# A change to a kernel

A Trainium2 kernel in raw Bass. Each change is traced through the code before it is run; then its result is given, and at the end why.

## The inputs

From the reference program:

~~~python
D_MODEL = 1024
BATCH = 1
SEQ = 512
DEPTH = 1
HEAD_DIM = 64
FOX_HEADS = 8
SB_HEADS = 4
POOL_GROUPS = 4
POOL_WINDOWS = (2, 4, 8, 16)
POOL_GROUP_DIM = 64
FOX_W = FOX_HEADS * HEAD_DIM
SB_W = SB_HEADS * HEAD_DIM
POOL_W = POOL_GROUPS * POOL_GROUP_DIM
D_MIX = FOX_W + POOL_W + SB_W
Q_BLOCK = 128
EPS = 1e-6
NEG = -1e30
IN_SPLITS = (
    FOX_W, FOX_W, FOX_W, FOX_W,
    FOX_HEADS,
    POOL_W, POOL_W,
    SB_W, SB_W, SB_W, SB_W,
)
D_IN = sum(IN_SPLITS)
DEPTH_2 = 2
N_A_LAYERS = DEPTH_2 // 2
N_B_LAYERS = DEPTH_2 - N_A_LAYERS
M_HEADS = 4
M_DV = D_MODEL // M_HEADS
M_DK = M_DV // 2
M_CHUNK = 64
GATE_CAP = 15.0
M_QK_W = M_HEADS * M_DK
M_V_W = M_HEADS * M_DV
M_IN_COLS = 2 * M_QK_W + 2 * M_V_W + 2 * M_HEADS
M_SPLITS = [M_QK_W, 2 * M_QK_W, 2 * M_QK_W + M_V_W, 2 * M_QK_W + 2 * M_V_W, 2 * M_QK_W + 2 * M_V_W + M_HEADS]
A_HEAD_DIM = 64
A_Q_HEADS = D_MODEL // A_HEAD_DIM
A_KV_HEADS = 4
A_GROUP = A_Q_HEADS // A_KV_HEADS
WINDOW = 128
PLE_DIM = 256
def setup_inputs(seed=0):
    out = dict(first_inputs(seed))
    for name, value in second_inputs(seed + 1).items():
        if name != "x":
            out[name + "_2"] = value
    return out
def setup_inputs(seed=0):
    import zlib
    import numpy as np
    out = dict(_drawn_inputs(seed))
    spreads = {}
    factors = {'norm_g': 4.388,
     'q_norm_g': 31.036,
     'k_norm_g': 26.308,
     'pool_scale': 22.882,
     'a_b_igate_2': 200.0,
     'a_head_norm_g_2': 200.0,
     'kv_b_2': 8.0,
     'b_b_q_2': 47.857,
     'b_sinks_2': 8.0,
     'b_b_o_2': 4.247,
     'ple_b_gate_2': 8.0,
     'a_b_fgate_2': 8.0}
    for name, (base, spread) in spreads.items():
        noise = np.random.default_rng([zlib.crc32(name.encode()), seed]).standard_normal(out[name].shape)
        drawn = base * np.exp(spread * noise) if base else spread * noise
        out[name] = __import__('jax').numpy.asarray(drawn.astype(out[name].dtype))
    for name, factor in factors.items():
        out[name] = (out[name] * factor).astype(out[name].dtype)
    return out
~~~

## The kernel

This version passes the check below. Parts that the changes do not touch are left out, as marked.

~~~python
from contextlib import ExitStack
import numpy as np
import concourse.bass as bass
from concourse import mybir
F32 = mybir.dt.float32
F32R = mybir.dt.float32r
I32 = mybir.dt.int32
BF16 = mybir.dt.bfloat16
ACT = mybir.ActivationFunctionType
ALU = mybir.AluOpType
P = 128
T = 512
NT = T // P
D = 1024
KD = D // P
D_FF = 4 * D
HALF_FF = D_FF // 2 // P
HD = 64
# ... lines 19 to 22 left out
PAD = POOL_WINDOWS[-1]
ROPE_DIM, ROPE_THETA = 16, 500000.0
ROPE_APART = 32
ALPHA = float((2 * 2) ** 0.25)
EPS, LN_EPS, CAP = 1e-6, 1e-5, 15.0
QK_SCALE = HD ** -0.5
NEG = -1e30
RAW_SLOTS, W_SLOTS = 2, 4
# ... lines 31 to 36 stand in the diff
PACKED_AT = {0: 0, 1: T, 3: T + 3 * P, 2: 2 * T}
PACKED = 2 * T + 2 * P
OUT1_ORDER = (0, 1, 2, 3, 6, 7, 4, 5)
_MLP = [("proj{0}a", 4, 0.25, "act"), ("up{0}a", 16, 1, "act"), ("down{0}a", 8, 2, "dve"), ("up{0}b", 16, 1, "act"),
        ("down{0}b", 8, 2, "dve"), ("proj{0}b", 4, 0.25, "act"), ("gate{0}", 8, 1, "dve")]
PHASES = [("qk1", 8, 1, "dve"), ("sbfg1", 11, 1, "act"), ("v1", 4, 1, "act"),
          ("late1", 6, 1, "act"), ("out1", 8, 1, "dve"),
# ... lines 44 to 50 stand in the diff
        self.first, self.tiles, self.per_tile, self.reader = first, tiles, per_tile, reader
        self.blocks = int(tiles * per_tile)
        self.last = first + self.blocks
        self.act_before, self.dve_before = act_before, dve_before
        self.before = act_before if reader == "act" else dve_before
        self.bank_read = {}
def plan():
    out, block, act, dve, held = {}, 0, 0, 0, {}
    for name, tiles, per_tile, reader in PHASES:
# ... lines 60 to 66 stand in the diff
        dve += tiles * (reader == "dve")
    return out, block
PLAN, N_BLOCKS = plan()
def constant_columns():
# ... lines 71 to 81 left out
    count = np.minimum(np.arange(PAD)[None, None, :] + 1.0, window[:, :, None])
# ... lines 83 to 103 left out
PARAM_WIDTHS = [("norm_g", 8), ("b_f", 1), ("q_norm_g", 1), ("k_norm_g", 1), ("pool_scale", 2), ("b_gates", 2),
                ("head_g", 8), ("b_rope", 10), ("sinks", Q_HEADS), ("b_o", 8),
                ("mix_g0", 8), ("mix_b0", 8), ("mlp_g0", 8), ("mlp_b0", 8), ("ple_b0", 8),
                ("mix_g1", 8), ("mix_b1", 8), ("mlp_g1", 8), ("mlp_b1", 8), ("ple_b1", 8), ("w_pool", 2 * P), ("b_v", 2 * P)]
PARAM_AT = {}
for _name, _width in PARAM_WIDTHS:
# ... lines 110 to 115 stand in the diff
        step(i, i)
    if full > 2:
        with eng.Fori(1, full) as g:
            for j in range(group):
                step(g * group + j, j)
    elif full == 2:
        for j in range(group):
            step(group + j, j)
    if full:
        for j in range(n - full * group):
            step(full * group + j, j)
def early(i, n):
    return isinstance(i, int) and i < n
def build(nc, x, weights, constants, params, positions, ple_in, out):
    with ExitStack() as ctx:
        def sb(name, shape, dt=F32, where=None):
            if where is None:
                return ctx.enter_context(nc.sbuf_tensor(name, shape, dt, side="right"))
            return where.enter_context(nc.sbuf_tensor(name, shape, dt, side="left"))
        def sem(name):
            return ctx.enter_context(nc.semaphore(name))
        X = sb("X", [P, KD, T])
        A_hi = sb("A_hi", [P, KD, T], F32R, ctx)
        A_lo = sb("A_lo", [P, KD, T], F32R, ctx)
        W_raw = sb("W_raw", [P, RAW_SLOTS, KD * P])
        W_hi = sb("W_hi", [P, W_SLOTS, KD * P], F32R, ctx)
        W_lo = sb("W_lo", [P, W_SLOTS, KD * P], F32R, ctx)
        CONST = sb("CONST", [P, CONSTANTS.shape[1]])
        PARAM = sb("PARAM", [P, N_PARAMS])
        SUM, SQSUM = sb("SUM", [P, T]), sb("SQSUM", [P, T])
        SQ = sb("SQ", [P, 2, T])
        MEAN = sb("MEAN", [P, T])
        COS, SIN = sb("COS", [P, T]), sb("SIN", [P, T])
        MIX = sb("MIX", [P, 2, T])
        SMALL = sb("SMALL", [P, 64])
# ... lines 151 to 158 left out
        with ExitStack() as part:
# ... lines 160 to 170 left out
            with ExitStack() as sub:
# ... lines 172 to 175 left out
                PR, PT = sb("PR", [P, 2, T], F32, sub), sb("PT", [P, 4, T], F32, sub)
# ... lines 177 to 186 left out
        with ExitStack() as part:
# ... lines 188 to 193 left out
            DEC = sb("DEC", [P, M_HEADS, PACKED], F32, part)
# ... lines 195 to 203 left out
            QK3 = sb("QK3", [P, 10, T], F32, part)
            V3 = sb("V3", [P, NT, 2, P], F32, part)
            RAWQ = sb("RAWQ", [P, 2, T], F32, part)
# ... lines 207 to 209 left out
            B_hi, B_lo = sb("B_hi", [P, KD, T], F32R, part), sb("B_lo", [P, KD, T], F32R, part)
# ... lines 211 to 220 left out
        PS = ctx.enter_context(nc.psum_tensor("PS", [P, 8, T], F32))
# ... lines 222 to 224 left out
        def param(name, i=0, rows=slice(None)):
            at = PARAM_AT[name][0]
            return PARAM[rows, at + i:at + i + 1]
# ... lines 228 to 232 left out
        w_hi, w_lo = sem("w_hi"), sem("w_lo")
        raw_hi, raw_lo = sem("raw_hi"), sem("raw_lo")
        block_done = sem("block_done")
        sums_read = {"act": sem("sums_read_act"), "dve": sem("sums_read_dve")}
        by_act, by_dve = sums_read["act"], sums_read["dve"]
        a_hi, a_lo = sem("a_hi"), sem("a_lo")
# ... lines 239 to 266 left out
        m_tanh, m_capped, m_soft, m_log_f, m_shifted, m_rows, m_cols_turned, m_cols = (
            sem("m_" + n) for n in ("tanh", "capped", "soft", "log_f", "shifted", "rows", "cols_turned", "cols"))
        m_spread, m_dec, m_scored, m_w, m_weighed, m_var, m_sd, m_normed, m_turned = (
            sem("m_" + n) for n in ("spread", "dec", "scored", "w", "weighed", "var", "sd", "normed", "turned"))
        m_scaled = sem("m_scaled")
        late_gates = sem("late_gates")
# ... lines 273 to 278 stand in the diff
                self.pairs, self.keys, self.column = pairs, keys, column
                self.scored = sem(name + "_scored")
# ... lines 281 to 287 left out
                self.read_by_dve = sem(name + "_read_by_dve")
# ... lines 289 to 292 left out
                self.shared = sem(name + "_shared")
                self.steps = per_pair * pairs
# ... lines 295 to 297 left out
            return 0, (i + 1) * P
        def swa_keys(i):
# ... lines 300 to 307 stand in the diff
        def fox_width(g):
            return sum(width for at, i, width in fox_blocks(g))
        FOX = Attention("fox", 4, 3, fox_keys, lambda i, h: 2 * i + h)
        SWA = Attention("swa", 8, NT, swa_keys, lambda i, h: NT * h + i)
        def window_columns(i):
            return slice(i % 2 * 2 * P + (P if i == 0 else 0), (i % 2 + 1) * 2 * P)
# ... lines 314 to 328 left out
        def packed(buffer, slot, j=None, skip=0, width=None):
# ... lines 330 to 347 left out
        class Own:
# ... lines 349 to 354 left out
            def wait(self):
                n = self.n
                if self.loop is not None:
                    n = self.start + (self.n - self.start) + self.loop * self.per
                self.eng.wait_ge(self.s, n)
# ... lines 360 to 365 left out
        A_STAGE = {n: i for i, n in enumerate(["norm", "mixed1", "x1", "mixed2", "ln0", "ln1", "ple0", "mixed3",
# ... lines 367 to 369 left out
        def _(sp):
            sp.dma_start(W_raw[:, 0, :], weights[0]).then_inc(w_in[0], 16)
            sp.dma_start(PARAM[:, 0:KD], params[:, 0:KD]).then_inc(g_in, 16)
            for part in range(X_PARTS):
                tiles = slice(part * KD // X_PARTS, (part + 1) * KD // X_PARTS)
                sp.dma_start(X[:, tiles, :], x[:, tiles, :]).then_inc(x_in[part], 16)
            sp.dma_start(W_raw[:, 1, :], weights[1]).then_inc(w_in[1], 16)
            sp.dma_start(CONST[:, 0:FIRST_CONSTANTS], constants[:, 0:FIRST_CONSTANTS]).then_inc(c_in, 16)
            sp.dma_start(PARAM[:, KD:], params[:, KD:]).then_inc(p_in, 16)
            def fetch(n, s):
                if early(n, RAW_SLOTS):
# ... lines 381 to 387 stand in the diff
            sp.wait_ge(half_embedded, 1)
            sp.dma_start(out[KD - 1][:, HALVES[0]], X[:, KD - 1, HALVES[0]]).then_inc(out_done, 16)
            sp.wait_ge(by_dve, PLAN["gate1"].before + KD)
            sp.dma_start(out[KD - 1][:, HALVES[1]], X[:, KD - 1, HALVES[1]]).then_inc(out_done, 16)
            sp.wait_ge(out_done, 16 * (KD + 1))
        @block.gpsimd
        def _(pool):
            def split(n, s, use):
                r = s % RAW_SLOTS
                pool.wait_ge(w_in[r], 16 * (use + 1))
                if not early(n, W_SLOTS):
                    pool.wait_ge(block_done, n - W_SLOTS + 1)
                pool.tensor_tensor(HOLD[:, 1 + s:2 + s], HOLD[:, 0:1], HOLD[:, 0:1], ALU.add)
                pool.tensor_scalar(W_hi[:, s, :], W_raw[:, r, :], 1.0, 1.0, ALU.mult, ALU.mult).then_inc(w_hi, 1)
                pool.wait_ge(w_hi, n + 1)
                pool.tensor_tensor(W_lo[:, s, :], W_raw[:, r, :], W_hi[:, s, :].bitcast(F32),
                                   ALU.subtract).then_inc(w_lo, 1)
# ... lines 405 to 409 left out
            with pool.Fori(1, N_BLOCKS // W_SLOTS) as g:
                for s in range(W_SLOTS):
                    split(g * W_SLOTS + s, s, g * uses + s // RAW_SLOTS)
            for n in range(N_BLOCKS // W_SLOTS * W_SLOTS, N_BLOCKS):
                split(n, n % W_SLOTS, n // RAW_SLOTS)
# ... lines 415 to 421 stand in the diff
                    if i in ph.bank_read:
                        reader, count = ph.bank_read[i]
                        pe.wait_ge(sums_read[reader], count)
                def low_products(k):
                    if k == 0 and apart:
                        pe.wait_ge(x1_lo, 1)
                    else:
                        pe.wait_ge(a_lo, ready_at + k + (0 if apart else 1))
                    moving = X1_lo[:] if k == 0 and apart else lo[:, k, :]
                    for i in range(WOVEN):
                        slot = (ph.first + i) % W_SLOTS
                        done = pe.matmul(PS[:, i, :], W_hi[:, slot, k * P:k * P + P], moving, start=False,
                                         stop=k == KD - 1)
                        if k == KD - 1:
                            done.then_inc(block_done, 1)
# ... lines 437 to 459 left out
                def tile_by_halves(j):
# ... lines 461 to 463 left out
                    for half, bank in zip(HALVES, HALF_BANKS):
                        for k in range(KD):
# ... lines 466 to 468 left out
                            done = pe.matmul(PS[:, bank, half], W_hi[:, slot, w], lo[:, k, half], start=False,
                                             stop=k == KD - 1)
                        done.then_inc(half_gated if half is HALVES[0] else block_done, 1)
                def tile(i, j):
# ... lines 473 to 484 left out
                    else:
                        pe.wait_ge(sums_read[ph.reader], ph.before + i - ACC + 1)
                    for b in range(per):
                        slot = (ph.first + j * per + b) % W_SLOTS
                        pe.wait_ge(w_lo, i * per + (ph.first + b + 1))
# ... lines 490 to 495 stand in the diff
                            first, last = at == 0, at == per * KD - 1
                            pe.matmul(PS[:, bank, :], W_hi[:, slot, w], hi[:, kk, :], start=first, stop=False)
                            pe.matmul(PS[:, bank, :], W_lo[:, slot, w], hi[:, kk, :], start=False, stop=False)
                            done = pe.matmul(PS[:, bank, :], W_hi[:, slot, w], lo[:, kk, :], start=False, stop=last)
                        done.then_inc(block_done, 1)
# ... lines 501 to 507 left out
            def value_product(phase, finished):
                ph, banks = PLAN[phase], VALUE_BANKS[phase]
                def multiply(b, t, k):
                    slot, tokens = (ph.first + b) % W_SLOTS, slice(t * P, t * P + P)
                    w = slice(k % 2 * T, k % 2 * T + T)
                    if k == 0 and banks[t] in ph.bank_read:
                        reader, count = ph.bank_read[banks[t]]
# ... lines 515 to 519 left out
                for b in range(ph.tiles - 1):
                    pe.wait_ge(w_lo, ph.first + b + 1)
                    for k in (2 * b, 2 * b + 1):
                        for t in range(NT):
                            done = multiply(b, t, k)
# ... lines 525 to 527 left out
                for t in range(NT):
                    for k in (2 * b, 2 * b + 1):
                        done = multiply(b, t, k)
                    done.then_inc(block_done if t == NT - 1 else finished, 1)
            def window_values(between):
                ph, banks = PLAN["v3"], VALUE_BANKS["v3"]
                def multiply(b, t, k):
# ... lines 535 to 537 left out
                    first, last = k == 0 and t % 2 == 0, k == KD - 1
# ... lines 539 to 572 left out
            def raw_product():
# ... lines 574 to 608 left out
                for i in range(1, ph.tiles):
# ... lines 610 to 613 left out
                    for k in range(KD):
# ... lines 615 to 618 left out
                        done = pe.matmul(PS[:, bank, :], W_lo[:, slot, w], R_hi[:, k, :], start=False, stop=k == KD - 1)
                        if i == 3 and k == 3:
                            spread_rstd(0)
                    done.then_inc(block_done, 1)
# ... lines 623 to 633 left out
                pe.matmul(bank, HEAD_MEAN_R[:], SQ_hi[:, i % 2, :], start=True, stop=False)
                pe.matmul(bank, HEAD_MEAN_R[:], SQ_lo[:, i % 2, :], start=False, stop=True).then_inc(qk_ms, 1)
# ... lines 636 to 641 stand in the diff
                    mm = pe.transpose(PS[:, share_bank(S, p), i * P:i * P + P], wide[:, i * P:i * P + P], const("ident"))
                mm.then_inc(S.spread, 1)
            def weigh_step(S, p, i, values, moving):
                keys_from, width = S.keys(i)
# ... lines 646 to 651 left out
            def forgetting_attention():
                def scores(g):
                    p = g // 3
                    if g >= 2:
                        pe.wait_ge(FOX.exped, 2 * (g - 1))
                    elif g == 1:
                        pe.wait_ge(by_act, PLAN["v1"].before + 2)
                    for at, i, width in fox_blocks(g):
                        for h in range(2):
                            half = slice(h * HD, h * HD + HD)
                            pe.matmul(PS[:, score_bank(g, h), at:at + width], QK[half, p, i * P:i * P + P],
                                      QK[half, p + 4, 0:width], start=at == 0, stop=False, skip_group_check=True)
                    for at, i, width in fox_blocks(g):
                        for h in range(2):
                            half = slice(h * HD, h * HD + HD)
                            pe.matmul(PS[:, score_bank(g, h), at:at + width], ONE_B[half, :], NEG_C[half, 2 * p + h, 0:width],
                                      start=False, stop=False, skip_group_check=True)
                    for at, i, width in fox_blocks(g):
                        for h in range(2):
                            mm = pe.matmul(PS[:, score_bank(g, h), at + width - P:at + width], IDENT_B[:], FOX_MASK_B[:],
                                           start=False, stop=True, skip_group_check=True)
                    mm.then_inc(FOX.scored, 1)
# ... lines 674 to 710 left out
                spread_inverse(FOX, FOX.pairs - 1)
                late_tile(1, 2, range(2, KD))
            def window_attention():
                def scores(g):
# ... lines 715 to 726 stand in the diff
                    for i in (2 * c, 2 * c + 1):
                        first, width = swa_keys(i)
                        for h in range(2):
                            half = slice(h * HD, h * HD + HD)
                            mm = pe.matmul(PS[:, score_bank(g, h), window_columns(i)], QK3[half, p + 2, i * P:i * P + P],
                                           QK3[half, p // 4, first:first + width], start=False, stop=True,
                                           skip_group_check=True)
                    mm.then_inc(SWA.scored, 1)
                def copied(v):
                    pe.wait_ge(SWA.read_by_dve if v % 2 else SWA.read_by_act, v // 2 + 1)
                def transposes(v):
# ... lines 738 to 740 left out
                    else:
                        pe.wait_ge(by_dve, PLAN["v3"].before + v + 1)
# ... lines 743 to 745 left out
                def weigh(v):
                    p, i = v // NT, v % NT
                    copied(v)
                    if i == 0 and p:
                        pe.wait_ge(mix_ready, 3 * KD + p)
# ... lines 751 to 770 stand in the diff
            def pool_product(c):
                pe.wait_ge(pooled, c + 1)
                at = PARAM_AT["w_pool"][0] + c * P
                pe.matmul(PS[:, 7 - c, :], PARAM[:, at:at + P], POOLED[:, c, :], start=True, stop=True).then_inc(pool_done, 1)
            def late_tile(i, bank, tiles=range(KD)):
                ph = PLAN["late1"]
                slot = (ph.first + i) % W_SLOTS
                pe.wait_ge(w_lo, ph.first + i + 1)
                for k in tiles:
# ... lines 780 to 782 left out
                    done = pe.matmul(PS[:, bank, :], W_hi[:, slot, w], A_lo[:, k, :], start=False, stop=k == KD - 1)
                if tiles[-1] == KD - 1:
                    done.then_inc(block_done, 1)
            def turn_late_values(i):
                pe.wait_ge(by_act, PLAN["late1"].before + 1 + i)
# ... lines 788 to 790 left out
            def stick_breaking():
                def scores(c):
                    if c == 0:
                        pe.wait_ge(mix_ready, KD + FOX_HEADS // 2)
                    for j in range(NT):
                        if c == 0 and j == 2:
                            pe.wait_ge(by_act, late + 2)
                        for h in (2 * c, 2 * c + 1):
                            half = slice(h % 2 * HD, h % 2 * HD + HD)
                            mm = pe.matmul(packed_scores(h, j), SBK[half, c, j * P:j * P + P], SBQ[half, c, j * P:T],
                                           start=j != 3, stop=True, skip_group_check=True)
                    for j in range(NT):
                        for h in (2 * c, 2 * c + 1):
                            mm = pe.matmul(packed_scores(h, j)[:, 0:P], IDENT_B[:], BEFORE_B[:], start=False, stop=True,
                                           skip_group_check=True)
                    mm.then_inc(sb_scored, 1)
                def sums(h):
                    def add(part, j):
# ... lines 809 to 879 left out
                def scores(h):
                    if h >= 2:
                        pe.wait_ge(m_w, h)
                    for j in (1, 3, 2, 0):
                        if h == 0 and j == 0:
                            pe.wait_ge(by_act, PLAN["out2"].act_before)
                        mm = pe.matmul(memory_scores(h, j), MQK[:, 2 * h + 1, j * P:j * P + P], MQK[:, 2 * h, j * P:T],
                                       start=j != 3, stop=True, skip_group_check=True)
                    mm.then_inc(m_scored, 1)
# ... lines 889 to 919 left out
            def layer_stats(n):
# ... lines 921 to 931 left out
                spread_columns(MEAN_AT, 4).then_inc(mean_ready, 1)
                project(l, half, 2, 1)
# ... lines 934 to 942 stand in the diff
                ph = PLAN[f"proj{l}" + half]
                slot, bank = ph.first % W_SLOTS, PROJECTION_BANKS[i]
                if k == 0:
                    if i == 0:
                        pe.wait_ge(p_lo, l + 1)
                        pe.wait_ge(w_lo, ph.first + 1)
                    if bank in ph.bank_read:
                        reader, count = ph.bank_read[bank]
                        pe.wait_ge(sums_read[reader], count)
# ... lines 952 to 955 left out
                if k == 1:
                    mm.then_inc(block_done if i == ph.tiles - 1 else proj_part, 1)
# ... lines 958 to 985 left out
            pe.wait_ge(by_act, PLAN["o2"].before + KD - 1)
# ... lines 987 to 989 left out
            from_a("out2", "mixed2", woven=True,
                   between=lambda k: [turn_memory(f) for f in between_tiles.get(k, ())])
            layer_stats(0)
            mlp(0)
# ... lines 994 to 1000 stand in the diff
        @block.scalar
        def _(act):
            own = Own(act, act_own)
            held, tables = [0], [8]
            def sums(phase, step):
                ph = PLAN[phase]
                def tile(i, j):
                    act.wait_ge(block_done, (i + 1) * int(ph.per_tile) + ph.first)
                    step(i, PS[:, j % ACC, :], ph.before + i)
                grouped(act, ph.tiles, tile, ACC)
            def split(source, k, stage, ready, at):
                act.wait_ge(ready, at)
                act.activation(A_hi[:, k, :], source, ACT.Copy).then_inc(a_hi, 1)
# ... lines 1014 to 1101 left out
            def widen(S, p):
                order = "p (i h) -> p i h" if S is FOX else "p (h i) -> p i h"
# ... lines 1104 to 1109 left out
            def forgetting_attention():
                def exponent(g, h):
# ... lines 1112 to 1114 left out
                    for first, i, width in fox_blocks(g):
                        at = FOX.column(i, h)
                        last = act.activation(PR[:, h, first:first + width], PS[:, score_bank(g, h), first:first + width],
                                              ACT.Exp, bias=SMALL[:, at:at + 1],
                                              accum_out=sum_columns(g // 3)[:, at:at + 1])
                    last.then_inc(FOX.exped, 1)
# ... lines 1121 to 1134 left out
                widen(FOX, FOX.pairs - 1)
            def window_attention():
# ... lines 1137 to 1142 stand in the diff
                    act.wait_ge(SWA.maxed, v // 2 + 1)
                    if v >= 4:
                        act.wait_ge(SWA.turned, v - 3)
                    act.activation(PR3[:, v % 4, h * width:h * width + width], PS[:, score_bank(v // 2, h), window_columns(i)],
                                   ACT.Exp, bias=SMALL[:, at:at + 1],
# ... lines 1148 to 1154 left out
                for g in range(2 * SWA.pairs):
                    p, c = g // 2, g % 2
                    exponent(2 * g, 0)
# ... lines 1158 to 1163 stand in the diff
                        copy(0)
                    if c == 0 and p:
# ... lines 1166 to 1299 left out
            def layer_norm(n, g, b, stage):
# ... lines 1301 to 1313 left out
                for k in range(KD):
                    act.wait_ge(normed, KD * n + k + 1)
                    act.activation(A_hi[:, k, :], X[:, k, :], ACT.Identity, scale=param(g, k), bias=param(b, k)).then_inc(a_hi, 1)
                    act.activation(X[:, k, :] if k else PS[:, 5, :], X[:, k, :], ACT.Identity, scale=param(g, k),
                                   bias=param(b, k)).then_inc(x_ready, 1)
                    if k == 3:
                        act.activation(X[:, 0, :], X[:, 0, :], ACT.Identity, scale=param(g, 0),
                                       bias=param(b, 0)).then_inc(x_home, 1)
# ... lines 1322 to 1342 left out
            def embed(l):
# ... lines 1344 to 1347 left out
                def gate(i, bank, at):
                    act.activation(bank, bank, ACT.Sigmoid, bias=param(f"ple_b{l}", i)).then_inc(gate_open, 1)
# ... lines 1350 to 1358 left out
                for i in range(KD - 1):
                    act.wait_ge(block_done, ph.first + i + 1)
# ... lines 1361 to 1363 left out
                act.wait_ge(block_done, ph.last)
                gate(KD - 1, PS[:, HALF_BANKS[1], HALVES[1]], None)
# ... lines 1366 to 1377 stand in the diff
            sums("sbfg1", gates_sb_pool)
            act.wait_ge(by_act, PLAN["v1"].before)
            act.activation(G1[:, 0:4, :], G1[:, 0:4, :], ACT.Silu).then_inc(late_gates, 1)
            def fox_gate_rows():
# ... lines 1382 to 1386 left out
                act.dma_start(SIN[:].bitcast(I32), positions.broadcast_to([P, T])).then_inc(pos_in, 16)
# ... lines 1388 to 1419 left out
            squares("out2", 0, 0)
            layer_norm(0, "mix_g0", "mix_b0", "ln0")
# ... lines 1422 to 1428 stand in the diff
            layer_norm(2, "mix_g1", "mix_b1", "ln2")
            mlp(1)
            embed(1)
        @block.vector
        def _(dve):
            own = Own(dve, dve_own)
            def low_part(k, stage_at, source, count=None):
                dve.wait_ge(a_hi, (k if count is None else count) + (stage_at + 1))
                dve.tensor_tensor(A_lo[:, k, :], source, A_hi[:, k, :].bitcast(F32), ALU.subtract).then_inc(a_lo, 1)
# ... lines 1438 to 1614 left out
            def window_attention():
                stage_at = KD * A_STAGE["mixed3"]
# ... lines 1617 to 1629 left out
                def copy(v):
# ... lines 1631 to 1634 left out
                    dve.tensor_copy(PT3[:, v % 4, 0:width], PS[:, 7, 0:width]).then_inc(SWA.read_by_dve, 1)
                def sinks(p):
                    dve.wait_ge(SWA.maxed, 2 * (p + 1))
                    dve.tensor_tensor(by_head(8), by_head(0), sink_pair(p).unsqueeze(2).broadcast_to([P, 2, NT]),
                                      ALU.add).then_inc(SWA.sink_in, 1)
                def inverse(p):
# ... lines 1641 to 1643 left out
                    own.wait()
                    dve.reciprocal(total, total).then_inc(SWA.inverted, 1)
                def mix(p):
                    dve.wait_ge(SWA.spread, p + 1)
                    dve.tensor_copy(SHARE3[:], PS[:, share_bank(SWA, p), :]).then_inc(SWA.shared, 1)
                    dve.wait_ge(SWA.shared, p + 1)
                    if p:
# ... lines 1651 to 1656 stand in the diff
                window_values(1)
                for g in range(2 * SWA.pairs):
# ... lines 1659 to 1666 left out
                        inverse(p - 1)
                    if c and p:
# ... lines 1669 to 1674 stand in the diff
                mix(SWA.pairs - 1)
                low_part(SWA.pairs - 1, stage_at, MIX[:, 0, :])
            def pool(c):
                if c == 0:
                    dve.wait_ge(by_act, PLAN["sbfg1"].act_before + 7)
# ... lines 1680 to 1682 left out
                for s in range(steps):
                    rows = slice(HD, P) if s == steps - 1 else slice(0, P)
                    own.wait()
# ... lines 1686 to 1688 left out
                own.wait()
# ... lines 1690 to 1877 left out
            def matrix_memory():
# ... lines 1879 to 1930 left out
                low_part(2, 24, MIX[:, 0, :])
                norm_scales(M_HEADS - 1, 1)
                for f in range(4, KD):
                    mix(f)
                    low_part(f - 1, 24, MIX[:, (f - 1) % 2, :])
# ... lines 1936 to 1953 stand in the diff
                dve.tensor_copy(MINUS_R[:, 0, :], const("minus_later"))
                dve.tensor_copy(MINUS_R[:, 1, :], const("minus_one")).then_inc(minus_in, 1)
                dve.tensor_copy(IDENT_B[:], const("ident"))
# ... lines 1957 to 1993 left out
def _blocks(w):
    k, m = w.shape
    if m % P:
        w = np.concatenate([w, np.zeros((k, P - m % P), w.dtype)], 1)
        m = w.shape[1]
    return w.reshape(k // D, KD, P, m // P, P).transpose(3, 0, 2, 1, 4).reshape(-1, P, D)
def _token_blocks(w):
    k = D // w.shape[1]
    return w.reshape(KD // k, k, P, D // k).transpose(0, 2, 1, 3).reshape(KD // k, P, D)
def _columns(v):
    return np.asarray(v).reshape(-1, P).T
def lay_out(a):
# ... lines 2006 to 2013 left out
    q_cols = np.concatenate([np.arange(h * HD, h * HD + HD) for h in Q_ORDER])
    half, rest = ROPE_DIM // 2, ROPE_DIM + ROPE_APART - ROPE_DIM // 2
    in_head = np.concatenate([np.arange(0, half), np.arange(ROPE_DIM, rest), np.arange(half, ROPE_DIM), np.arange(rest, HD)])
    q_rope = np.concatenate([h * HD + in_head for h in Q_ORDER])
    k_rope = np.concatenate([h * HD + in_head for h in range(256 // HD)])
    stream = [_blocks(w) for w in (fq, fk, ff, sq, sk, px, fg)] + [_token_blocks(fv)]
# ... lines 2020 to 2022 left out
    def mlp(l):
# ... lines 2024 to 2028 left out
        for s in (0, half):
            yield _blocks(up[:, s:s + half])
            yield _blocks(down[s:s + half])
# ... lines 2032 to 2039 stand in the diff
        c[at:at + v.size, 0] = v
        return c
# ... lines 2042 to 2084 left out
~~~

## The check

Each version is built for the chip and then run in the instruction-level simulator with its race detector on. The run must end, and the outputs must be finite and agree with the reference within bounds. A version can fail by a data race, a semaphore race, a deadlock, NaN or inf, wrong values, a read of memory that it has not written, or a refusal by the build. The simulator fills memory that was never written with NaN and refuses most reads of bytes that still belong to an earlier tile.

## Change 1, to the kernel above

~~~diff
--- before.py
+++ after.py
@@ -31,6 +31,9 @@
 X_PARTS = 4
 WOVEN = 3
 ACC = 4
+ROPE_TILES = (0, 2, 3, 4, 5, 1, 6, 7, 8, 9)
+ROPE_FIRST = 4
+ROPED_FOR_PAIR = (2, 3, 4, 5, 7, 8, 9, 10)
 PROJECTION_BANKS = (0, 1, 3, 7)
 VALUE_BANKS = {"v1": (4, 5, 6, 7), "v2a": (1, 2, 3, 0), "v2b": (4, 5, 6, 7), "v3": (6, 7)}
 VALUE_BANKS.update({f"proj{l}{half}": PROJECTION_BANKS for l in range(2) for half in "ab"})
@@ -44,7 +47,7 @@
           ("qk2", 9, 1, "act"), ("v2a", 4, 1, "act"), ("v2b", 4, 1, "act"), ("o2", 8, 1, "act"),
           ("out2", 8, 1, "dve")]
 PHASES += [(n.format(0), t, b, e) for n, t, b, e in _MLP]
-PHASES += [("rope3", 10, 1, "act"), ("v3", 2, 1, "dve"), ("out3", 8, 1, "dve")]
+PHASES += [("rope3", 4, 1, "act"), ("v3", 2, 1, "dve"), ("rope3b", 6, 1, "act"), ("out3", 8, 1, "dve")]
 PHASES += [(n.format(1), t, b, e) for n, t, b, e in _MLP]
 class Phase:
     def __init__(self, first, tiles, per_tile, act_before, dve_before, reader):
@@ -60,7 +63,7 @@
         ph = out[name] = Phase(block, tiles, per_tile, act, dve, reader)
         ph.bank_read = dict(held)
         banks = VALUE_BANKS.get(name, [i % ACC for i in range(tiles)])
-        if name != "late1":
+        if name not in ("late1", "rope3b"):
             held.update({bank: (reader, ph.before + i + 1) for i, bank in enumerate(banks)})
         block += out[name].blocks
         act += tiles * (reader == "act")
@@ -110,6 +113,15 @@
     PARAM_AT[_name] = (sum(w for _, w in PARAM_AT.values()), _width)
 N_PARAMS = sum(w for _, w in PARAM_WIDTHS)
 Q_ORDER = [(2 * g + half) * 4 + j for g in range(2) for j in range(4) for half in range(2)]
+FILLED_IN = (1, 2, 4, 6, 8, 10)
+OUT3_EARLY = {11: (0, 1), 12: (2, 3), 13: (4,), 15: (5,)}
+def filling(g):
+    for n, last in enumerate(FILLED_IN):
+        first = FILLED_IN[n - 1] + 1 if n else 0
+        if first <= g <= last:
+            each = KD // (last - first + 1)
+            return [(n, k) for k in range((g - first) * each, (g - first + 1) * each)]
+    return []
 def grouped(eng, n, step, group=4):
     full = n // group
     for i in range(min(n, group)):
@@ -273,6 +285,7 @@
         x1_hi, x1_lo = sem("x1_hi"), sem("x1_lo")
         half_gated, half_embedded = sem("half_gated"), sem("half_embedded")
         HALVES, HALF_BANKS = (slice(0, 2 * P), slice(2 * P, T)), (3, 5)
+        halves_swapped = [sem(f"halves_swapped{n}") for n in range(2)]
         rope_swapped, roped, window_set = sem("rope_swapped"), sem("roped"), sem("window_set")
         class Attention:
             def __init__(self, name, pairs, per_pair, keys, column):
@@ -300,8 +313,13 @@
             return (0, P) if i == 0 else ((i - 1) * P, 2 * P)
         MEAN_AT, RSTD_AT = 48, 60
         O_BANK, SPREAD_BANK = 1, 0
+        FILL_BANK = 0
         def share_bank(S, p):
-            return 6 if S is SWA and p == SWA.pairs - 1 else SPREAD_BANK
+            if S is FOX:
+                return SPREAD_BANK
+            return 6 if p == SWA.pairs - 1 else 7
+        def raw_rope(n):
+            return (RAWQ[:, 1, :], MIX[:, 1, :])[n % 2]
         FOX_GROUPS = [[(0, 0), (P, 1)], [(0, 2)], [(0, 3)]]
         def fox_blocks(g):
             return [(at, i, (i + 1) * P) for at, i in FOX_GROUPS[g % 3]]
@@ -381,7 +399,29 @@
                     return
                 sp.wait_ge(w_lo, n - RAW_SLOTS + 1)
                 sp.dma_start(W_raw[:, s, :], weights[n]).then_inc(w_in[s], 16)
-            grouped(sp, N_BLOCKS, fetch, RAW_SLOTS)
+            def fetches(first, last):
+                whole, end = -(-first // RAW_SLOTS), last // RAW_SLOTS
+                for n in range(first, min(last, whole * RAW_SLOTS)):
+                    fetch(n, n % RAW_SLOTS)
+                if whole < end:
+                    with sp.Fori(whole, end) as g:
+                        for s in range(RAW_SLOTS):
+                            fetch(g * RAW_SLOTS + s, s)
+                for n in range(max(first, end * RAW_SLOTS), last):
+                    fetch(n, n % RAW_SLOTS)
+            def swap_halves(n):
+                sp.wait_ge(by_act, PLAN["rope3b"].act_before + n + 1)
+                if n >= 2:
+                    sp.wait_ge(roped, ROPE_FIRST + n - 1)
+                for to in range(0, P, ROPE_APART):
+                    rows, swapped = slice(to, to + ROPE_APART), slice(to ^ ROPE_APART, (to ^ ROPE_APART) + ROPE_APART)
+                    sp.dma_start(SQ[rows, n % 2, :], raw_rope(n)[swapped, :]).then_inc(halves_swapped[n % 2], 16)
+            ahead = PLAN["rope3b"].first + W_SLOTS + RAW_SLOTS
+            fetches(RAW_SLOTS, ahead)
+            for n in range(PLAN["rope3b"].tiles):
+                swap_halves(n)
+                fetch(ahead + n, (ahead + n) % RAW_SLOTS)
+            fetches(ahead + PLAN["rope3b"].tiles, N_BLOCKS)
             for i in range(KD - 1):
                 sp.wait_ge(by_dve, PLAN["gate1"].before + i + 1)
                 sp.dma_start(out[i], X[:, i, :]).then_inc(out_done, 16)
@@ -415,7 +455,7 @@
         @block.tensor
         def _(pe):
             def product(phase, hi, lo, ready, ready_at, beside=None, woven=False,
-                        between=None, by_halves=False, apart=False, order=range(KD)):
+                        between=None, by_halves=False, apart=False, order=range(KD), begun=0):
                 ph = PLAN[phase]
                 per = max(1, int(ph.per_tile))
                 def bank_free(i):
@@ -490,6 +530,8 @@
                         for count, k in enumerate(order):
                             kk = b * KD + k
                             at = b * KD + count
+                            if early(i, 1) and count < begun:
+                                continue
                             if early(i, 1):
                                 pe.wait_ge(ready, ready_at + at + 1)
                             w = slice(k * P, k * P + P)
@@ -636,6 +678,8 @@
             def spread_inverse(S, p):
                 wide = TO_TURN[:] if S is FOX else RAWQ[:, 0, :]
                 pe.wait_ge(S.widened, p + 1)
+                if S is SWA and p < SWA.pairs - 1:
+                    pe.wait_ge(SWA.read_by_dve, 2 * p + 3)
                 if S is FOX and p == 0:
                     pe.wait_ge(by_act, PLAN["late1"].before + 1)
                 for i in range(NT):
@@ -715,12 +759,14 @@
                     p, c = g // 2, g % 2
                     if g == 0:
                         pe.wait_ge(window_set, 1)
-                        pe.wait_ge(roped, 3)
-                        pe.wait_ge(by_act, PLAN["rope3"].before + 8)
+                        pe.wait_ge(roped, ROPED_FOR_PAIR[0])
+                        pe.wait_ge(by_act, PLAN["rope3"].before + ROPE_FIRST)
                     elif g == 1:
-                        pe.wait_ge(roped, 10)
+                        pe.wait_ge(roped, ROPE_FIRST)
                     else:
                         pe.wait_ge(SWA.exped, 4 * (g - 1))
+                        if c == 0 and ROPED_FOR_PAIR[p] > ROPE_FIRST:
+                            pe.wait_ge(roped, ROPED_FOR_PAIR[p])
                     for h in range(2):
                         pe.matmul(PS[:, score_bank(g, h), :], IDENT_B[:], WINDOW_B[:, 2 * c * P:2 * c * P + T], start=True,
                                   stop=False, skip_group_check=True)
@@ -751,20 +797,50 @@
                     width = SWA.width(v)
                     weigh_step(SWA, p, i, lambda p, j: V3[:, j, p // 4, :],
                                lambda h, at: PT3[:, v % 4, h * width + at:h * width + at + P]).then_inc(SWA.weighed, 1)
+                def fill(units):
+                    ph = PLAN["rope3b"]
+                    for n, k in units:
+                        slot = (ph.first + n) % W_SLOTS
+                        if k == 0:
+                            pe.wait_ge(w_lo, ph.first + n + 1)
+                            if n:
+                                pe.wait_ge(by_act, ph.act_before + n)
+                        w = slice(k * P, k * P + P)
+                        pe.matmul(PS[:, FILL_BANK, :], W_hi[:, slot, w], B_hi[:, k, :], start=k == 0, stop=False)
+                        pe.matmul(PS[:, FILL_BANK, :], W_lo[:, slot, w], B_hi[:, k, :], start=False, stop=False)
+                        done = pe.matmul(PS[:, FILL_BANK, :], W_hi[:, slot, w], B_lo[:, k, :], start=False, stop=k == KD - 1)
+                        if k == KD - 1:
+                            done.then_inc(block_done, 1)
+                def begin_out3(tiles):
+                    ph, stage_at = PLAN["out3"], KD * A_STAGE["mixed3"]
+                    slot = ph.first % W_SLOTS
+                    for k in tiles:
+                        if k == 0:
+                            pe.wait_ge(w_lo, ph.first + 1)
+                            pe.wait_ge(by_act, PLAN["rope3b"].act_before + PLAN["rope3b"].tiles)
+                        pe.wait_ge(a_lo, stage_at + k + 1)
+                        w = slice(k * P, k * P + P)
+                        pe.matmul(PS[:, 0, :], W_hi[:, slot, w], A_hi[:, k, :], start=k == 0, stop=False)
+                        pe.matmul(PS[:, 0, :], W_lo[:, slot, w], A_hi[:, k, :], start=False, stop=False)
+                        pe.matmul(PS[:, 0, :], W_hi[:, slot, w], A_lo[:, k, :], start=False, stop=False)
                 scores(0)
                 window_values(lambda: scores(1))
                 for g in range(2 * SWA.pairs):
+                    units = filling(g)
                     transposes(2 * g)
-                    if g == 0:
-                        scores(2)
+                    if g % 2 and g > 1:
+                        spread_inverse(SWA, g // 2 - 1)
+                    fill(units[:len(units) // 2])
+                    if g % 2 and g > 1:
+                        pe.wait_ge(SWA.shared, g // 2)
                     transposes(2 * g + 1)
+                    fill(units[len(units) // 2:])
+                    begin_out3(OUT3_EARLY.get(g, ()))
+                    if g < 2 * SWA.pairs - 2:
+                        scores(g + 2)
                     if g:
                         weigh(2 * g - 2)
                         weigh(2 * g - 1)
-                        if g % 2 == 0:
-                            spread_inverse(SWA, g // 2 - 1)
-                    if 0 < g < 2 * SWA.pairs - 2:
-                        scores(g + 2)
                 weigh(SWA.steps - 2)
                 weigh(SWA.steps - 1)
                 spread_inverse(SWA, SWA.pairs - 1)
@@ -934,9 +1010,10 @@
                 spread_rstd(n + 1)
                 project(l, half, 3, 0)
                 project(l, half, 3, 1)
-            def from_a(phase, stage, beside=None, woven=False, between=None, by_halves=False, apart=False, order=range(KD)):
+            def from_a(phase, stage, beside=None, woven=False, between=None, by_halves=False, apart=False, order=range(KD),
+                       begun=0):
                 product(phase, A_hi, A_lo, a_lo, KD * A_STAGE[stage], beside=beside, woven=woven,
-                        between=between, by_halves=by_halves, apart=apart, order=order)
+                        between=between, by_halves=by_halves, apart=apart, order=order, begun=begun)
             def from_embedded(phase, beside=None, woven=False):
                 product(phase, B_hi, B_lo, a_lo, KD * A_STAGE["ple0"], beside=beside, woven=woven)
             def project(l, half, i, k):
@@ -994,7 +1071,7 @@
             embed(0)
             from_embedded("rope3", woven=True)
             window_attention()
-            from_a("out3", "mixed3")
+            from_a("out3", "mixed3", begun=sum(len(tiles) for tiles in OUT3_EARLY.values()))
             layer_stats(2)
             mlp(1)
             embed(1)
@@ -1137,6 +1214,13 @@
                 def mixed(p):
                     act.wait_ge(mix_ready, 3 * KD + p + 1)
                     act.activation(A_hi[:, p, :], MIX[:, 0, :], ACT.Copy).then_inc(a_hi, 1)
+                def take_rope(n):
+                    ph = PLAN["rope3b"]
+                    act.wait_ge(block_done, ph.first + n + 1)
+                    if n >= 2:
+                        act.wait_ge(roped, ROPE_FIRST + n - 1)
+                    act.activation(raw_rope(n), PS[:, FILL_BANK, :], ACT.Identity,
+                                   bias=param("b_rope", ROPE_TILES[ROPE_FIRST + n])).then_inc(by_act, 1)
                 def exponent(v, h):
                     p, i, width = v // NT, v % NT, SWA.width(v)
                     at = SWA.column(i, h)
@@ -1158,6 +1242,8 @@
                     if g >= 2:
                         copy(2 * g - 2)
                     exponent(2 * g, 1)
+                    if g - 1 in FILLED_IN:
+                        take_rope(FILLED_IN.index(g - 1))
                     exponent(2 * g + 1, 0)
                     exponent(2 * g + 1, 1)
                     if g == 1:
@@ -1366,12 +1452,13 @@
             def rope(i, bank, at):
                 if i >= 2:
                     act.wait_ge(roped, i - 1)
+                tile = ROPE_TILES[i]
                 for to in range(0, P, ROPE_APART):
                     rows, swapped = slice(to, to + ROPE_APART), slice(to ^ ROPE_APART, (to ^ ROPE_APART) + ROPE_APART)
                     last = act.activation(PS[rows, 4 + i % 2, :], bank[swapped], ACT.Identity,
-                                          bias=param("b_rope", i, swapped))
+                                          bias=param("b_rope", tile, swapped))
                 last.then_inc(rope_swapped, 1)
-                act.activation(RAWQ[:, i % 2, :], bank, ACT.Identity, bias=param("b_rope", i)).then_inc(by_act, 1)
+                act.activation(RAWQ[:, i % 2, :], bank, ACT.Identity, bias=param("b_rope", tile)).then_inc(by_act, 1)
             first_norm()
             for n in (0, 1):
                 head_squares(n)
@@ -1422,7 +1509,7 @@
             mlp(0)
             embed(0)
             sums("rope3", rope)
-            act.wait_ge(roped, 10)
+            act.wait_ge(roped, ROPE_FIRST)
             load_table(ACT.Exp)
             window_attention()
             squares("out3", 2, 1)
@@ -1651,6 +1738,17 @@
                         dve.wait_ge(a_lo, stage_at + p)
                     dve.wait_ge(SWA.weighed, NT * (p + 1))
                     dve.tensor_tensor(MIX[:, 0, :], PS[:, O_BANK, :], SHARE3[:], ALU.mult).then_inc(mix_ready, 1)
+                def rope_filled(n):
+                    tile = ROPE_TILES[ROPE_FIRST + n]
+                    s = 1.0 if tile < 2 else QK_SCALE
+                    dve.wait_ge(by_act, PLAN["rope3b"].act_before + n + 1)
+                    own(dve.scalar_tensor_tensor(out=QK3[:, tile, :], in0=raw_rope(n), scalar=s, in1=COS[:], op0=ALU.mult,
+                                                 op1=ALU.mult))
+                    dve.wait_ge(halves_swapped[n % 2], 64 * (n // 2 + 1))
+                    own(dve.scalar_tensor_tensor(out=SQ[:, n % 2, :], in0=SQ[:, n % 2, :], scalar=s, in1=SIN[:], op0=ALU.mult,
+                                                 op1=ALU.mult))
+                    own.wait()
+                    dve.tensor_tensor(QK3[:, tile, :], QK3[:, tile, :], SQ[:, n % 2, :], ALU.add).then_inc(roped, 1)
                 maxima(0)
                 maxima(1)
                 window_values(0)
@@ -1669,6 +1767,8 @@
                         mix(p - 1)
                     if c == 0 and p >= 2:
                         low_part(p - 2, stage_at, MIX[:, 0, :])
+                    if g - 2 in FILLED_IN:
+                        rope_filled(FILLED_IN.index(g - 2))
                 copy(SWA.steps - 1)
                 inverse(SWA.pairs - 1)
                 low_part(SWA.pairs - 2, stage_at, MIX[:, 0, :])
@@ -1936,18 +2036,19 @@
                 low_part(KD - 1, 24, MIX[:, (KD - 1) % 2, :])
             def rope():
                 ph = PLAN["rope3"]
-                for i in range(10):
-                    s = 1.0 if i < 2 else QK_SCALE
+                for i in range(ROPE_FIRST):
+                    tile = ROPE_TILES[i]
+                    s = 1.0 if tile < 2 else QK_SCALE
                     dve.wait_ge(rope_swapped, i + 1)
                     if i:
                         dve.wait_ge(roped, i)
                     own(dve.scalar_tensor_tensor(out=PS[:, 4 + i % 2, :], in0=PS[:, 4 + i % 2, :], scalar=s, in1=SIN[:],
                                                  op0=ALU.mult, op1=ALU.mult))
                     dve.wait_ge(by_act, ph.before + i + 1)
-                    own(dve.scalar_tensor_tensor(out=QK3[:, i, :], in0=RAWQ[:, i % 2, :], scalar=s, in1=COS[:],
+                    own(dve.scalar_tensor_tensor(out=QK3[:, tile, :], in0=RAWQ[:, i % 2, :], scalar=s, in1=COS[:],
                                                  op0=ALU.mult, op1=ALU.mult))
                     own.wait()
-                    dve.tensor_tensor(QK3[:, i, :], QK3[:, i, :], PS[:, 4 + i % 2, :], ALU.add).then_inc(roped, 1)
+                    dve.tensor_tensor(QK3[:, tile, :], QK3[:, tile, :], PS[:, 4 + i % 2, :], ALU.add).then_inc(roped, 1)
             def copy_constants():
                 dve.wait_ge(c_rest, 16)
                 dve.tensor_copy(HEAD_MEAN_R[:], const("head_mean")).then_inc(head_mean_in, 1)
@@ -2032,8 +2133,10 @@
         yield proj[1:2]
         yield _blocks(a["ple_w_gate_2"][l])
     stream += list(mlp(0))
-    stream += [_blocks(w) for w in (a["kv_w_2"][:, k_rope], a["b_w_q_2"][0][:, q_rope])]
-    stream += [_token_blocks(a["kv_w_2"][:, 256:512]), _blocks(a["b_w_o_2"][0][q_cols])]
+    rotary = np.concatenate([a["kv_w_2"][:, k_rope], a["b_w_q_2"][0][:, q_rope]], 1)
+    rotary = np.concatenate([rotary[:, tile * P:tile * P + P] for tile in ROPE_TILES], 1)
+    stream += [_blocks(rotary[:, :ROPE_FIRST * P]), _token_blocks(a["kv_w_2"][:, 256:512]), _blocks(rotary[:, ROPE_FIRST * P:])]
+    stream += [_blocks(a["b_w_o_2"][0][q_cols])]
     stream += list(mlp(1))
     def col(v, at=0):
         c = np.zeros((P, 1), np.float32)
~~~

### Trace

1. Hunks in order.
- Constants: `ROPE_TILES`, `ROPE_FIRST = 4`, `ROPED_FOR_PAIR`.
- `PHASES`: `rope3` 10 becomes `rope3` 4, `v3` 2, `rope3b` 6. `plan` keeps `rope3b` out of `held`.
- `FILLED_IN`, `OUT3_EARLY`, `filling`.
- Two semaphores `halves_swapped`.
- `FILL_BANK = 0`; SWA share bank moves from 0 to 7 (6 for the last pair); `raw_rope` is RAWQ slot 1 or MIX slot 1.
- SP: `fetches`, `swap_halves` into SQ.
- `product`: `begun`.
- `spread_inverse`: wait on `read_by_dve`.
- PE window attention: `fill`, `begin_out3`, new order of spreads, scores and weighs.
- ACT: `take_rope`, tile-indexed bias, `roped` wait 4.
- DVE: `rope_filled`, shortened `rope`.
- `lay_out`: permuted weight stream.

2. Counts and weights. 4+2+6 = 12 blocks, as 10+2 before; by_act still gains 10 and by_dve 2 before `out3`, so later `before` values match. The stream yields rotary tiles 0–3 of `ROPE_TILES`, then v3, then six more: the order of `PHASES`. Bias and QK3 destination use the tile, and `s` tests `tile < 2`. `grouped` with n = 4 runs four plain steps and no loop or tail. The rest of `product`'s woven path is left out.

3. `ROPED_FOR_PAIR`. Pair p reads QK3 tiles p+2 and p//4. Tile 2 is second in `ROPE_TILES` (2), tile 5 fifth (5); pair 4 needs tiles 1 and 6, sixth and seventh (7); pair 7 needs tile 9 (10). All entries agree. For g = 1, `roped` 4 also frees banks 4 and 5, which `rope` uses in place.

4. `filling`. g=0 gives n=0, k 0–3; g=1 k 4–7; g=2 all of n=1; 3–4 n=2; 5–6 n=3; 7–8 n=4; 9–10 n=5. Does fill 0 overwrite bank 0 before rope3 tile 0 is read? `scores(0)` has already waited `PLAN["rope3"].before + ROPE_FIRST`. For n ≥ 1 the wait `by_act, ph.act_before + n` is met by `take_rope(n-1)`. Closed.

5. ACT against PE. `take_rope(n)` sits in ACT trip FILLED_IN[n]+1 (2,3,5,7,9,11), after `exponent(2g, 1)`. It needs PE trip g-1 through its second fill. Fill n+1 in PE trip g waits for it; ACT reaches it with scores issued in trip g-2 and transposes of trip g-1. No cycle. Its `roped` wait for n=2 is 5, from `rope_filled(0)` in DVE trip 3, earlier than ACT trip 5; n=5 needs 8, from DVE trip 8.

6. Shared raw buffers. `take_rope(n)` rewrites slot n%2 after `roped` ROPE_FIRST+n-1, which is `rope_filled(n-2)`; that waited for the DMA copy, so both DVE and DMA reads are over. RAWQ slot 1 was last read by rope tile 3, covered by `act.wait_ge(roped, ROPE_FIRST)`. MIX slot 1 is not touched by `mix`, which writes slot 0; `widen`'s product is read from RAWQ slot 0. Aliases in the left-out allocations cannot be seen.

7. The DMA swap. Four copies of 32 rows fill all 128 rows of `SQ[:, n % 2, :]`, each adding 16: 64 per n on semaphore n%2. DVE waits 64, 64, 128, 128, 192, 192. The Trainium skill's DMA page warns that two DMAs sharing a semaphore can satisfy a wait early; here each wait is for the full sum of every copy issued on that semaphore, and the next same-parity batch waits for `roped` first. Closed. SQ is overwritten for n ≥ 2 only after `rope_filled(n-2)`. COS, SIN, SQ and raw all start at partition 0, legal for DVE.

8. SP ring. Put f = rope3b.first; ahead = f+6. Fetch f+5 waits w_lo f+4, whose last split needs block_done f, that is v3 finished: no fill needed. After swap 0, fetch f+6 waits w_lo f+5, split f+4, block_done f+1: fill 0. After swap n, fetch f+6+n needs fill n, already implied by `take_rope(n)`. Fill 4 needs block f+4, fetched before any swap. `fetches(2, ahead)`, the six fetches after the swaps and `fetches(ahead+6, N_BLOCKS)` cover every block from 2 on once, with odd heads and tails handled. No deadlock on the weight side.

9. Bank 7. In PE trip g = 2p+3, `spread_inverse(SWA, p)` waits `read_by_dve` 2p+3; the last odd transpose before it is v = 2g-1 = 4p+5, copy number 2p+3. The spread is read by `mix(p)` into SHARE3, which raises `shared` to p+1, and PE waits `shared, g // 2` = p+1 before `transposes(2g+1)`. First trip g=3 (p=0), last g=15 (p=6); p=7 keeps bank 6. No overlap of PE writes with DVE reads.

10. Does DVE reach `mix` in the same trip? It needs `weighed` 4(p+1): v = 4p+3 is weighed in PE trip 2p+2, before. It needs the widened inverse, which ACT prepares from `inverse`. Rewriting RAWQ slot 0 by the next `widen` follows the next `inverse`, which follows this `mix` on DVE, which waited for `spread`. Ordered through `inverted` if, as the name suggests, `widen` waits on it; those lines are left out.

11. The tight point: `scores(g + 2)` now follows the `shared` wait in odd trips, and for pair 7 it waits `roped` 10 in PE trip 12 while `rope_filled(5)` is in DVE trip 12. Does DVE wait for scores(14), through a maxima, earlier in trip 12? The maxima call in the loop is in left-out lines. If DVE trip g takes maxima(g+1), its scores come from PE trip g-1 and nothing cycles; a maxima(g+2) ahead of `mix` would hang already at g=3. ACT's exponent(2g) needs only maxima(g), and maxima 0 and 1 stand before the loop, which fits either form. The printed lines show no cycle; this remains open.

12. `begin_out3`. Low parts come in DVE trips 4,6,8,10,12,14 for k = 0..5. PE trip 11 uses 0,1; trip 12 uses 2,3; trip 13 uses 4; trip 15 uses 5: all from earlier DVE trips. In trip 11 the by_act wait for all six rope3b tiles is met in ACT trip 11 by `take_rope(5)`, and frees bank 0. No later SWA write uses bank 0. Weight block f+6 is fetched after swap 0.

13. `begun` = 2+2+1+1 = 6. Tile 0 skips counts 0–5, so `first` never fires again, and counts 6, 7 add with stop on 7. The start on k=0 was given in `begin_out3`, one start for the bank. Tile 1 writes O_BANK 1 only after tile 0 waited for low part 7, which follows the last `mix`. Closed. A_hi and A_lo are read at index k only after their own `a_lo`, and `low_part` waits `a_hi`.

14. B_hi and B_lo are now read until trip 10. B shares its part with QK3 and V3, and no printed line of window attention writes it. Later SQ use by `squares("out3", ...)` follows `roped` 10 through scores and exponents.

15. Weighing: counts, slots and banks close. The riskiest new access is the spread into bank 7 between two transposes; `SWA.read_by_dve, 2 * p + 3` and `SWA.shared, g // 2` close it. The remaining risk is a hang from the left-out position of the maxima, or a hidden alias of SQ, RAWQ slot 1 or B. The forecast is a pass.

Verdict before the run: it passes the check (chance of passing: 76 in 100).

### Result

The version passed the check. It also gave the right result on a Trainium2 chip.

## Why change 1 passed

A near version failed with a semaphore race:

~~~text
SemaphoreRace: DVE (I-10119) waits for semaphore $206 halves_swapped >= 64, which can be met by SP (I-87) (incremented it to 16), SP (I-88) (incremented it to 32), SP (I-89) (incremented it to 48), SP (I-90) (incremented it to 64) and also by SP (I-94) (incremented it to 80), SP (I-95) (incremented it to 96), SP (I-96) (incremented it to 112), SP (I-97) (incremented it to 128): on hardware the wait may pass after either.
~~~

From that version to this one:

~~~diff
--- before.py
+++ after.py
@@ -286,5 +286,5 @@
         half_gated, half_embedded = sem("half_gated"), sem("half_embedded")
         HALVES, HALF_BANKS = (slice(0, 2 * P), slice(2 * P, T)), (3, 5)
-        halves_swapped = sem("halves_swapped")
+        halves_swapped = [sem(f"halves_swapped{n}") for n in range(2)]
         rope_swapped, roped, window_set = sem("rope_swapped"), sem("roped"), sem("window_set")
         class Attention:
@@ -416,5 +416,5 @@
                 for to in range(0, P, ROPE_APART):
                     rows, swapped = slice(to, to + ROPE_APART), slice(to ^ ROPE_APART, (to ^ ROPE_APART) + ROPE_APART)
-                    sp.dma_start(SQ[rows, n % 2, :], raw_rope(n)[swapped, :]).then_inc(halves_swapped, 16)
+                    sp.dma_start(SQ[rows, n % 2, :], raw_rope(n)[swapped, :]).then_inc(halves_swapped[n % 2], 16)
             ahead = PLAN["rope3b"].first + W_SLOTS + RAW_SLOTS
             fetches(RAW_SLOTS, ahead)
@@ -1745,5 +1745,5 @@
                     own(dve.scalar_tensor_tensor(out=QK3[:, tile, :], in0=raw_rope(n), scalar=s, in1=COS[:], op0=ALU.mult,
                                                  op1=ALU.mult))
-                    dve.wait_ge(halves_swapped, 64 * (n + 1))
+                    dve.wait_ge(halves_swapped[n % 2], 64 * (n // 2 + 1))
                     own(dve.scalar_tensor_tensor(out=SQ[:, n % 2, :], in0=SQ[:, n % 2, :], scalar=s, in1=SIN[:], op0=ALU.mult,
                                                  op1=ALU.mult))
~~~

The easiest place to break was the SP-to-DVE handover of the swapped halves. Each `swap_halves(n)` issues four DMAs of 16, so one batch adds 64. Only `if n >= 2:` makes SP wait on `roped`, so batches 0 and 1 may be in flight together.

The near version counted both on one semaphore. DVE's `>= 64` could then be met by I-87 to I-90 (likely n=0) or by I-94 to I-97 (likely n=1), as the message says.

Here `halves_swapped[n % 2]` separates them, and `64 * (n // 2 + 1)` gives targets 64, 128, 192 on each semaphore. The next batch of the same parity waits `roped` at `ROPE_FIRST + n - 1`. For n=2 that is 5, raised by `rope_filled(0)` after its own wait, so no later copy can supply an earlier target.

The rule comes from the message, that a wait must not be satisfiable by different increments. The Trainium skill's DMA page agrees: one semaphore per in-flight slot. This version also gave the right result on a chip; the near version on a chip was not run.

The trace in hindsight. The forecast was right. Step 7 decided it: it counted 64 per batch, targets 64, 64, 128, 128, 192, 192, and named the `roped` wait before the next same-parity batch. Steps 6, 10 and 11 leaned on left-out lines (aliases, what `widen` waits for, the place of `maxima`). The passing run settles the simulator side: no hang, and no race through those buffers was reported. The right result on a chip adds one run without visible harm.

To carry over. When DMA batches through two alternating buffers signal a consumer, check whether two batches can be in flight on one semaphore. Give each buffer its own semaphore, and check that its next batch is ordered after the consumer's wait on the previous one, or after the increments which that wait counts.
